# A change to a kernel

A Trainium2 kernel in raw Bass. Each change is traced through the code before it is run; then its result is given, and at the end why.

## The inputs

From the reference program:

~~~python
D_MODEL = 1024
BATCH = 1
SEQ = 512
DEPTH = 1
DEC_BATCH = 1
DEC_SEQ = 1024
PAST_LEN = 128
RMS_EPS = 1e-6
ATT_HEADS = 4
ATT_QK_DIM = 64
ATT_V_DIM = 2 * ATT_QK_DIM
ATT_WIDTH = ATT_HEADS * ATT_V_DIM
ROPE_DIM = ATT_QK_DIM // 4
ROPE_THETA = 500000.0
Q_BLOCK = 128
SSM_HEADS = 8
SSM_HEAD_DIM = 64
SSM_WIDTH = SSM_HEADS * SSM_HEAD_DIM
SSM_GROUPS = 2
SSM_STATE = 128
CONV_WIDTH = 5
CHUNK = 128
DT_MIN = 0.001
DT_MAX = 0.1
MIX_WIDTH = ATT_WIDTH + SSM_WIDTH
Q_COLS = ATT_HEADS * 2 * ATT_QK_DIM
K_COLS = ATT_HEADS * 2 * ATT_QK_DIM
V_COLS = ATT_WIDTH
Z_COLS = SSM_WIDTH
XBC_COLS = SSM_WIDTH + 2 * SSM_GROUPS * SSM_STATE
DT_COLS = 2 * SSM_HEADS
IN_COLS = Q_COLS + K_COLS + V_COLS + Z_COLS + XBC_COLS + DT_COLS
IN_SPLITS = (Q_COLS, Q_COLS + K_COLS, Q_COLS + K_COLS + V_COLS,
             Q_COLS + K_COLS + V_COLS + Z_COLS,
             Q_COLS + K_COLS + V_COLS + Z_COLS + XBC_COLS)
N_EXPERTS = 16
EXPERT_FF = 1024
CAPACITY_FACTOR = 2
~~~

The reference program's inputs, by name, type and shape:

~~~text
x_prompt: float32 [1, 512, 1024]
x_sample: float32 [1, 1024, 1024]
norm1_g: float32 [1, 1024]
w_in: float32 [1, 1024, 3088]
lam_qk: float32 [1, 4, 64]
attn_sub_g: float32 [1, 128]
conv_w: float32 [1, 5, 1024]
conv_b: float32 [1, 1024]
dt_bias: float32 [1, 2, 8]
a_log: float32 [1, 2, 8]
d_skip: float32 [1, 8]
ssm_norm_g: float32 [1, 512]
w_out: float32 [1, 1024, 1024]
norm2_g: float32 [1, 1024]
w_router: float32 [1, 1024, 16]
w_gate: float32 [1, 16, 1024, 1024]
w_up: float32 [1, 16, 1024, 1024]
w_down: float32 [1, 16, 1024, 1024]
final_g: float32 [1024]
~~~

## The kernel

This version passes the check below. Parts that the changes do not touch are left out, as marked.

~~~python
from contextlib import ExitStack
import concourse.bass as bass
from concourse import mybir
ALU = mybir.AluOpType
ACT = mybir.ActivationFunctionType
AX = mybir.AxisListType
F32 = mybir.dt.float32
F32R = mybir.dt.float32r
BF16 = mybir.dt.bfloat16
U32 = mybir.dt.uint32
P = 128
D = 1024
KT = D // P
CW = 256
BLK = 512
TPB = BLK // P
EPS = 1e-6
LAM_INIT = 0.2
HEADS = 4
SH = 8
NE = 16
NM = 25
NCH = 13
NR = 13
SEQS = [(0, 8, (0, 1), 128), (8, 4, (2,), 64)]
NT = 12
FIRST_CHUNK = {0: 0, 1: 13, 2: 30}
FIRST_OUT_CHUNK = (26, 43)
MOE_CHUNK = 47
ECH = 12
TILES = 20
TOK = 192
PAR = {}
# ... lines 34 to 38 left out
NPAR = _at
CST = {n: (i * P, i * P + P) for i, n in enumerate(("ident", "cum_f", "cum_b", "neg_f", "neg_b", "rot", "ones"))}
NCST = P * len(CST)
class Order:
    def __init__(self, engine, sem):
        self.engine, self.sem, self.n = engine, sem, 0
    def step(self, ins):
        self.n += 1
        ins.then_inc(self.sem, 1)
    def wait(self):
        self.engine.wait_ge(self.sem, self.n)
    def link(self, ins):
        self.step(ins)
        self.wait()
def hybrid_encoder(nc, x, w_in, w_out, w_moe, params, consts, rope, gains, y):
    ctx = ExitStack()
    KB = 1024
    base = 16640
    def at(name, kb, shape, dt=F32):
        return nc.alloc_sbuf_tensor_at(name, shape, dt, offset=base + int(kb * KB) // 32 * 32)
    def sem(name):
        return ctx.enter_context(nc.semaphore(name))
    with ctx:
# ... lines 62 to 69 left out
        LX = 1028
        xbc = at("xbc", 128, [P, 8, LX])
        S0 = 160.25
# ... lines 73 to 106 left out
        xe_s = at("xe_s", 48, [P, D])
        xe_p = at("xe_p", 52, [P, D])
        xT = at("xT", 56, [P, KT, 2 * TOK], F32R)
        hid = at("hid", 68, [P, KT, 2 * TOK], F32R)
# ... lines 111 to 115 left out
        ye_p = at("ye_p", 92, [64, D])
        tp = at("tp", 96, [64, 2, 2 * CW])
# ... lines 118 to 120 left out
        old = (MOE_CHUNK % 2, 1 - MOE_CHUNK % 2)
        moe_raw = [wraw[:, old[0], :], wraw[:, old[1], :], wraw_x[:, 0, :], wraw_x[:, 1, :]]
        moe_hi = [whi[:, old[0]], whi[:, old[1]], whi_x[:, 0], whi_x[:, 1]]
        moe_lo = [wlo[:, old[0]], wlo[:, old[1]], wlo_x[:, 0], wlo_x[:, 1]]
        down_hi, down_lo = (whi, whi_x), (wlo, wlo_x)
        moe_src = [8 + old[j - 8] if j in (8, 9) else j for j in range(ECH)]
        yin = at("yin", 100, [P, 4, D])
        yout = at("yout", 116, [P, 3, D])
        gain = at("gain", 184.5, [P, D])
        junk = at("junk", 188.5, [P, D], BF16)
        osq = at("osq", 188.5, [P, 512])
        cst = at("cst", 190.5, [P, NCST])
        par = at("par", 194, [P, NPAR])
        o = 194 + NPAR * 4 / KB + 0.1
        small = at("small", o, [P, 8, NT])
# ... lines 136 to 146 left out
        gate_s = at("gate_s", o + 2.4, [P, NE])
        gate_p = at("gate_p", o + 2.5, [64, NE])
        idx_s = at("idx_s", o + 2.6, [P, NE], U32)
        idx_p = at("idx_p", o + 2.7, [64, NE], U32)
        gcur_s = at("gcur_s", o + 2.8, [P, 1])
        gcur_p = at("gcur_p", o + 2.85, [64, 1])
        gi_s = at("gi_s", o + 2.9, [P, 1], U32)
        gi_p = at("gi_p", o + 2.95, [64, 1], U32)
        si_s = at("si_s", o + 3.0, [P, 1], U32)
        si_p = at("si_p", o + 3.05, [64, 1], U32)
        pmark2 = at("pmark2", o + 3.3, [1, 8])
        pmark = at("pmark", o + 3.2, [1, 8])
        mark = at("mark", o + 3.1, [1, 16])
        mark2 = at("mark2", o + 4.7, [1, 16])
        psum = ctx.enter_context(nc.psum_tensor("psum", [P, 8 * 512], F32))
        pb = [psum[:, i * 512:(i + 1) * 512] for i in range(8)]
        z_dram = nc.dram_tensor("z_scratch", (3, P, 4, BLK), F32).ap()
        h2_dram = nc.dram_tensor("h2_scratch", (NT * P, D), F32).ap()
        acc_dram = nc.dram_tensor("acc_scratch", (NT * P, D), F32).ap()
        def c(name):
            a, b = CST[name]
            return cst[:, a:b]
        def p_(name, i=None, n=None):
            a, b = PAR[name]
            return par[:, a:b] if i is None else par[:, a + i:a + i + (n or 1)]
        ident = c("ident")
        cst_in, par_in = sem("cst_in"), sem("par_in")
        gain_in = sem("gain_in")
# ... lines 175 to 179 left out
        w_hi_done, w_lo_done = sem("w_hi_done"), sem("w_lo_done")
# ... lines 181 to 217 left out
        xs_in, xp_in = sem("xs_in"), sem("xp_in")
        xturn, xhi_done, xlo_done = sem("xturn"), sem("xhi_done"), sem("xlo_done")
        tile_done, red_done, silu_done, hm_done = sem("tile_done"), sem("red_done"), sem("silu_done"), sem("hm_done")
        hhi_done, hlo_done = sem("hhi_done"), sem("hlo_done")
        ys_done, tp_done, yp_done = sem("ys_done"), sem("tp_done"), sem("yp_done")
        sc_s, sc_p = sem("sc_s"), sem("sc_p")
        y_in = [sem(f"y_in{i}") for i in range(4)]
        fss, fms, frms, fy = sem("fss"), sem("fms"), sem("frms"), sem("fy")
        y_out = [sem(f"y_out{i}") for i in range(3)]
        half_added, adds_done, scattered = sem("half_added"), sem("adds_done"), sem("scattered")
        block = ctx.enter_context(nc.Block())
        def block_tile(b):
            return {0: 0, 1: TPB, 2: 0}[b]
        def chunk_used(eng, g):
            if g < 0:
                return
            for s in (1, 0):
                if g >= FIRST_OUT_CHUNK[s] and (s == 1 or g < FIRST_CHUNK[2]):
                    nt = SEQS[s][1]
                    done = 4 * SEQS[0][1] if s else 0
                    eng.wait_ge(op_done, done + nt * (g - FIRST_OUT_CHUNK[s] + 1))
                    return
            b = max(b for b in range(3) if g >= FIRST_CHUNK[b])
            eng.wait_ge(col_done, NM * b + min(2 * (g - FIRST_CHUNK[b] + 1), NM))
        def turn_bank(t, q):
            return pb[(6, 4)[t % 2] + q]
        def down_banks(half):
            return (pb[4], pb[5]) if half == 0 else (pb[2], pb[3])
        def turned(kk):
            return pb[6 + kk % 2].rearrange("p (k n) -> p k n", k=2)[:, :, 0:TOK]
        def used(j):
            return 2 * (j + 1) if j < 8 else 16 + 2 * ((j - 8) // 2 + 1)
        def row_bank(n):
            return pb[(2, 3, 6, 7)[n % 4]]
        Q_PIECES = ((0, 0), (0, 1), (1, 1), (1, 0))
        def q_pieces(u):
            return (Q_PIECES[0:1], Q_PIECES[1:2], Q_PIECES[2:4], ())[u % 4]
        def k_pieces(u, nt):
            return [c_ for c_ in range(2) if u % nt == nt // 2 - 2 + c_]
        def phase(eng, n, but=None):
            for s in (phase_act, phase_dve, phase_pool):
                if s is not but:
                    eng.wait_ge(s, n)
        @block.sync
        def _(sp):
            sp.dma_start(cst[:, :], consts).then_inc(cst_in, 16)
            sp.dma_start(par[:, :], params).then_inc(par_in, 16)
            def load(g, src):
                if g >= 2:
                    sp.wait_ge(w_lo_done, g - 1)
                sp.dma_start(wraw[:, g % 2, :], src).then_inc(raw_in[g % 2], 16)
            sp.wait_ge(xin_in[1], 16)
            for s, (_, _, blocks, _) in enumerate(SEQS):
                for b in blocks:
                    for j in range(NCH):
                        load(FIRST_CHUNK[b] + j, w_in[j])
                for j in range(4):
                    load(FIRST_OUT_CHUNK[s] + j, w_out[j])
            load(MOE_CHUNK, w_moe[0])
            load(MOE_CHUNK + 1, w_moe[1])
            phase(sp, 13)
            for i in (2, 3):
                sp.dma_start(moe_raw[i], w_moe[i]).then_inc(moe_raw_in[i][0], 16)
            def load_moe(e, j):
                sp.wait_ge(w_lo_done, e * ECH + (MOE_CHUNK + j + 1))
                i = ECH * ((j + 4) // ECH) + moe_src[(j + 4) % ECH]
                sp.dma_start(moe_raw[j % 4], w_moe[bass.ds(e * ECH + i, 1), :, :].rearrange("a p n -> (a p) n")
                             ).then_inc(moe_raw_in[j % 4][0], 16)
            with sp.Fori(0, NE - 1) as e:
                for j in range(ECH):
                    load_moe(e, j)
            for j in range(ECH - 4):
                sp.wait_ge(w_lo_done, (NE - 1) * ECH + MOE_CHUNK + j + 1)
                sp.dma_start(moe_raw[j % 4], w_moe[(NE - 1) * ECH + moe_src[j + 4]]).then_inc(moe_raw_in[j % 4][0], 16)
            sp.wait_ge(sc_s, 16 * NE)
            sp.wait_ge(sc_p, 16 * NE)
            for t in range(NT + 3):
                if t < NT:
                    if t >= 4:
                        sp.wait_ge(fy, t - 3)
                    sp.dma_start(yin[:, t % 4, :], acc_dram[t * P:(t + 1) * P, :]).then_inc(y_in[t % 4], 16)
                if t >= 3:
                    i = t - 3
                    sp.wait_ge(fy, i + 1)
                    sp.dma_start(y[i * P:(i + 1) * P, :], yout[:, i % 3, :]).then_inc(y_out[i % 3], 16)
            for i in range(3):
                sp.wait_ge(y_out[i], 16 * (NT // 3))
        @block.gpsimd
        def _(pool):
            own = Order(pool, own_pool)
            def load_tile(t):
                if t >= 2:
                    pool.wait_ge(h_turned, 2 * (t - 1))
                pool.dma_start(xin[:, t % 2, :], x[t * P:(t + 1) * P, :]).then_inc(xin_in[t % 2], 16)
            load_tile(0)
            load_tile(1)
            pool.dma_start(gain[:, :], gains[0]).then_inc(gain_in, 16)
            for s, (t0, nt, blocks, cap) in enumerate(SEQS):
                ph = 7 * s
                L = nt * P
# ... lines 318 to 444 left out
            phase(pool, 14, phase_pool)
            def gather(e1, first=False):
                if not first:
                    pool.wait_ge(adds_done, e1 * 2 - 1)
                pool.wait_ge(idx_ready, e1 + 1)
                pool.tensor_tensor(pmark[:, 0:1], pmark[:, 1:2], pmark[:, 2:3], ALU.add).then_inc(adds_done, 1)
                pool.indirect_dma_start(out=xe_s[:, :], out_offset=None, in_=h2_dram,
                                        in_offset=bass.IndirectOffsetOnAxis(ap=gi_s[:, 0:1], axis=0)
                                        ).then_inc(xs_in, 16)
                pool.indirect_dma_start(out=xe_p[0:64, :], out_offset=None, in_=h2_dram,
                                        in_offset=bass.IndirectOffsetOnAxis(ap=gi_p[:, 0:1], axis=0)
                                        ).then_inc(xp_in, 16)
            def expert(e, last):
                if not last:
                    pool.wait_ge(xturn, (e + 1) * 4)
                    gather(e + 1)
                pool.wait_ge(cur_ready, e + 1)
                pool.wait_ge(ys_done, e * 2 + 3)
                pool.wait_ge(yp_done, e * 2 + 2)
                pool.wait_ge(adds_done, e * 2 + (1 if last else 2))
                pool.tensor_tensor(pmark[:, 0:1], pmark[:, 1:2], pmark[:, 2:3], ALU.add).then_inc(adds_done, 1)
                pool.indirect_dma_start(out=acc_dram, in_=ye_s[:, :], in_offset=None, compute_op=ALU.add,
                                        out_offset=bass.IndirectOffsetOnAxis(ap=si_s[:, 0:1], axis=0)
                                        ).then_inc(sc_s, 16)
                pool.indirect_dma_start(out=acc_dram, in_=ye_p[:, :], in_offset=None, compute_op=ALU.add,
                                        out_offset=bass.IndirectOffsetOnAxis(ap=si_p[:, 0:1], axis=0)
                                        ).then_inc(sc_p, 16)
                pool.wait_ge(sc_s, e * 16 + 16)
                pool.wait_ge(sc_p, e * 16 + 16)
                pool.wait_ge(scattered, e + 1)
                pool.tensor_tensor(pmark[:, 3:4], pmark[:, 1:2], pmark[:, 2:3], ALU.add).then_inc(scattered, 1)
            pool.memset(pmark[:, :], 0.0).then_inc(own_pool, 1)
            pool.memset(pmark2[:, :], 0.0).then_inc(scattered, 1)
            own.n += 1
            own.wait()
            gather(0, True)
            pool.dma_start(gain[:, :], gains[2]).then_inc(gain_in, 16)
            with pool.Fori(0, NE - 1) as e:
                expert(e, False)
            expert(NE - 1, True)
        @block.scalar
        def _(act):
            own = Order(act, own_act)
            tables = []
            def split(g):
                act.wait_ge(raw_in[g % 2], 16 * (g // 2 + 1))
                chunk_used(act, g - 2)
                act.activation(whi[:, g % 2, :, :], wraw[:, g % 2, :].rearrange("p (k n) -> p k n", k=KT), ACT.Copy
                               ).then_inc(w_hi_done, 1)
            def rms(t):
                act.wait_ge(xin_in[t % 2], 16 * (t // 2 + 1))
                act.activation(junk[:, :], xin[:, t % 2, :], ACT.Square, accum_out=small[:, 0, t:t + 1]
                               ).then_inc(ss_done, 1)
                act.wait_ge(ms_done, t + 1)
                act.activation(small[:, 2, t:t + 1], small[:, 1, t:t + 1], ACT.Sqrt).then_inc(rms_done, 1)
# ... lines 500 to 506 left out
            def end():
                act.activation(mark[0:1, 4:5], mark[0:1, 5:6], ACT.Copy).then_inc(phase_act, 1)
            def use_table(function):
                tables.append(function)
                act.activation(mark2[0:1, len(tables):len(tables) + 1], mark2[0:1, 0:1], function)
# ... lines 512 to 529 left out
            for s, (t0, nt, blocks, cap) in enumerate(SEQS):
                ph = 7 * s
                L = nt * P
# ... lines 533 to 592 left out
                for u in range(4 * nt + 2):
                    U = 4 * t0 + u
# ... lines 595 to 604 left out
                    if u >= 2:
                        w = u - 2
                        W = 4 * t0 + w
# ... lines 608 to 728 left out
                end()
            phase(act, 14, phase_act)
            def turned_out(n, pairs):
                for kk in pairs:
                    act.wait_ge(xturn, n * 4 + kk + 1)
                    act.activation(xT[:, 2 * kk:2 * kk + 2, 0:TOK], turned(kk), ACT.Copy).then_inc(xhi_done, 1)
            def expert(e, last):
                act.activation(mark2[0:1, 15:16], mark2[0:1, 0:1], ACT.Silu)
                for j in range(ECH):
                    if not (last and j >= ECH - 2):
                        i = j + 2
                        landed, before = moe_raw_in[i % 4]
                        act.wait_ge(landed, e * (16 * ECH // 4) + 16 * (before + i // 4 + 1))
                        act.wait_ge(tile_done, e * TILES + 2 + (used(j - 2) if j >= 2 else 0))
                        act.activation(moe_hi[i % 4], moe_raw[i % 4].rearrange("p (k n) -> p k n", k=KT), ACT.Copy
                                       ).then_inc(w_hi_done, 1)
                    if j < 8 and j % 2:
                        for ft in range(2):
                            act.wait_ge(red_done, e * 16 + 4 + 2 * (j - 1) + ft + 1)
                            act.wait_ge(hm_done, e * 8 + 2 + j - 1)
                            act.activation(sg[:, ft, :], gr[:, ft, :], ACT.Silu).then_inc(silu_done, 1)
                    if j in (2, 4, 6, 7):
                        f0 = j - 2 if j < 7 else 6
                        for ft in range(2):
                            act.wait_ge(hm_done, e * 8 + 2 + f0 + ft + 1)
                            act.activation(hid[:, f0 + ft, 0:TOK], hm[:, ft, :], ACT.Copy).then_inc(hhi_done, 1)
                    if j == 7 and not last:
                        turned_out(e + 1, (0, 1))
                    if j in (9, 11):
                        half = (j - 9) // 2
                        bank_s, bank_p = down_banks(half)
                        act.wait_ge(tile_done, e * TILES + 2 + used(j))
                        if half == 0:
                            act.wait_ge(cur_ready, e + 1)
                        act.activation(tp[:, half, :], bank_p[64:P, :], ACT.Copy).then_inc(tp_done, 1)
                        act.activation(ye_s[:, half * BLK:(half + 1) * BLK], bank_s, ACT.Copy,
                                       scale=gcur_s[:, 0:1]).then_inc(ys_done, 1)
                    if j == 9 and not last:
                        turned_out(e + 1, (2, 3))
            split(MOE_CHUNK + 1)
            turned_out(0, range(4))
            with act.Fori(0, NE - 1) as e:
                expert(e, False)
            expert(NE - 1, True)
            use_table(ACT.Sqrt)
            for t in range(NT + 1):
                if t < NT:
                    act.wait_ge(y_in[t % 4], 16 * (t // 4 + 1))
                    if t:
                        act.wait_ge(fss, t)
                    act.activation(junk[:, :], yin[:, t % 4, :], ACT.Square, accum_out=small[:, 0, t:t + 1]
                                   ).then_inc(fss, 1)
                if t >= 1:
                    act.wait_ge(fms, t)
                    act.activation(small[:, 2, t - 1:t], small[:, 1, t - 1:t], ACT.Sqrt).then_inc(frms, 1)
        @block.vector
        def _(dve):
            own = Order(dve, own_dve)
            tt, ts, stt = dve.tensor_tensor, dve.tensor_scalar, dve.scalar_tensor_tensor
            def split(g):
                dve.wait_ge(w_hi_done, g + 1)
                tt(wlo[:, g % 2, :, :], wraw[:, g % 2, :].rearrange("p (k n) -> p k n", k=KT),
                   whi[:, g % 2, :, :].bitcast(F32), ALU.subtract).then_inc(w_lo_done, 1)
            def end():
                dve.memset(mark[0:1, 8:9], 0.0).then_inc(phase_dve, 1)
            def normed(t):
                dve.wait_ge(ss_done, t + 1)
                ts(small[:, 1, t:t + 1], small[:, 0, t:t + 1], 1.0 / D, EPS, ALU.mult, ALU.add).then_inc(ms_done, 1)
                dve.wait_ge(rms_done, t + 1)
                own.link(dve.reciprocal(small[:, 3, t:t + 1], small[:, 2, t:t + 1]))
                stt(out=xin[:, t % 2, :], in0=xin[:, t % 2, :], scalar=small[:, 3, t:t + 1], in1=gain[:, :],
                    op0=ALU.mult, op1=ALU.mult).then_inc(hn_done, 1)
            def tokens_lo(t):
                for q in range(2):
                    dve.wait_ge(ht_hi_done, 2 * t + q + 1)
                    at_ = (slice(None), slice(4 * q, 4 * q + 4), slice(t % TPB * P, t % TPB * P + P))
                    tt(ht_lo[at_], turn_bank(t, q).rearrange("p (k n) -> p k n", k=4),
                       ht_hi[at_].bitcast(F32), ALU.subtract).then_inc(ht_lo_done, 1)
            def choose(s, n):
                L, o_ = SEQS[s][1] * P, 128 * s + 8 * n
                tv, ti = topv[:, o_:o_ + 8], topi[:, o_:o_ + 8]
                own.link(dve.max(tv, affT[:, 0:L]))
                own.link(dve.max_index(ti, tv, affT[:, 0:L]))
                own.link(dve.match_replace(affT[:, 0:L], tv, affT[:, 0:L], -1.0))
            def chosen(s):
                cols = slice(128 * s, 128 * s + SEQS[s][3])
                own.link(dve.tensor_copy(topf[:, cols], topi[:, cols]))
                own.link(ts(topf[:, cols], topf[:, cols], float(SEQS[s][0] * P), None, ALU.add))
# ... lines 817 to 832 left out
            for s, (t0, nt, blocks, cap) in enumerate(SEQS):
                ph = 7 * s
                L = nt * P
# ... lines 836 to 904 left out
                W = 16 * nt
                sl = slice(0, W)
                def rep(ap):
                    return ap.unsqueeze(1).to_broadcast([P, nt, 16])
                def grid(i):
                    return dts[:, i, sl].rearrange("p (t n) -> p t n", n=16)
# ... lines 911 to 929 left out
                def weights(w):
                    W = 4 * t0 + w
# ... lines 932 to 956 left out
                for u in range(4 * nt + 2):
                    U = 4 * t0 + u
# ... lines 959 to 1142 left out
            def next_indices(e1):
                dve.tensor_copy(gi_s[:, :], idx_s[:, bass.ds(e1, 1)])
                dve.tensor_copy(gi_p[:, :], idx_p[:, bass.ds(e1, 1)]).then_inc(idx_ready, 1)
            def turned_out(n, pairs):
                for kk in pairs:
                    dve.wait_ge(xhi_done, n * 4 + kk + 1)
                    tt(xT[:, 2 * kk:2 * kk + 2, TOK:2 * TOK],
                       turned(kk), xT[:, 2 * kk:2 * kk + 2, 0:TOK].bitcast(F32), ALU.subtract).then_inc(xlo_done, 1)
            def expert(e, last):
                for j in range(ECH):
                    if j == 0 and not last:
                        dve.wait_ge(xs_in, e * 16 + 16)
                        dve.wait_ge(xp_in, e * 16 + 16)
                        next_indices(e + 1)
                    if j == 7:
                        dve.wait_ge(scattered, e + 1)
                        dve.wait_ge(ys_done, e * 2 + 1)
                        dve.tensor_copy(gcur_s[:, :], gate_s[:, bass.ds(e, 1)])
                        dve.tensor_copy(gcur_p[:, :], gate_p[:, bass.ds(e, 1)])
                        dve.tensor_copy(si_s[:, :], idx_s[:, bass.ds(e, 1)])
                        dve.tensor_copy(si_p[:, :], idx_p[:, bass.ds(e, 1)]).then_inc(cur_ready, 1)
                    if not (last and j >= ECH - 2):
                        i = j + 2
                        dve.wait_ge(w_hi_done, e * ECH + MOE_CHUNK + i + 1)
                        tt(moe_lo[i % 4], moe_raw[i % 4].rearrange("p (k n) -> p k n", k=KT),
                           moe_hi[i % 4].bitcast(F32), ALU.subtract).then_inc(w_lo_done, 1)
                    if j < 8:
                        for ft in range(2):
                            dve.wait_ge(tile_done, e * TILES + 2 + 2 * j + ft + 1)
                            dve.tensor_reduce((ur if j % 2 else gr)[:, ft, :],
                                              pb[2 * (j % 2) + ft][:, 0:2 * TOK].rearrange("p (a n) -> p n a", a=2),
                                              AX.X, ALU.add).then_inc(red_done, 1)
                    if j < 8 and j % 2:
                        for ft in range(2):
                            dve.wait_ge(silu_done, e * 8 + (j - 1) + ft + 1)
                            dve.wait_ge(red_done, e * 16 + 4 + 2 * j + ft + 1)
                            if j > 1:
                                dve.wait_ge(hlo_done, e * 8 + (j - 3) + ft + 1)
                            tt(hm[:, ft, :], sg[:, ft, :], ur[:, ft, :], ALU.mult).then_inc(hm_done, 1)
                    if j in (2, 4, 6, 7):
                        for ft in range(2):
                            f = (j - 2 if j < 7 else 6) + ft
                            dve.wait_ge(hhi_done, e * 8 + f + 1)
                            tt(hid[:, f, 256:384], hm[:, ft, 0:P], hid[:, f, 0:P].bitcast(F32), ALU.subtract)
                            tt(hid[:, f, 192:256], hm[:, ft, P:TOK], hid[:, f, P:TOK].bitcast(F32), ALU.subtract
                               ).then_inc(hlo_done, 1)
                    if j == 7 and not last:
                        turned_out(e + 1, (0, 1))
                    if j in (9, 11):
                        half = (j - 9) // 2
                        dve.wait_ge(tp_done, e * 2 + half + 1)
                        a = ye_p[:, half * BLK:(half + 1) * BLK]
                        tt(a, down_banks(half)[1][0:64, :], tp[:, half, :], ALU.add).then_inc(half_added, 1)
                        dve.wait_ge(half_added, e * 2 + half + 2)
                        ts(a, a, gcur_p[:, 0:1], None, ALU.mult).then_inc(yp_done, 1)
                    if j == 9 and not last:
                        turned_out(e + 1, (2, 3))
            next_indices(0)
            split(MOE_CHUNK + 1)
            turned_out(0, range(4))
            with dve.Fori(0, NE - 1) as e:
                expert(e, False)
            expert(NE - 1, True)
            dve.wait_ge(gain_in, 16 * 4)
            for i in range(NT + 1):
                if i < NT:
                    dve.wait_ge(fss, i + 1)
                    ts(small[:, 1, i:i + 1], small[:, 0, i:i + 1], 1.0 / D, EPS, ALU.mult, ALU.add).then_inc(fms, 1)
                if i >= 1:
                    t = i - 1
                    dve.wait_ge(frms, t + 1)
                    own.link(dve.reciprocal(small[:, 3, t:t + 1], small[:, 2, t:t + 1]))
                    if t >= 3:
                        dve.wait_ge(y_out[t % 3], 16 * (t // 3))
                    stt(out=yout[:, t % 3, :], in0=yin[:, t % 4, :], scalar=small[:, 3, t:t + 1], in1=gain[:, :],
                        op0=ALU.mult, op1=ALU.mult).then_inc(fy, 1)
        @block.tensor
        def _(pe):
            mm = pe.matmul
            pe.wait_ge(cst_in, 16)
            pe.wait_ge(par_in, 16)
            def split3(out, wh, wl, xh, xl, first, final, **kw):
                mm(out, wh, xh, start=first, stop=False, **kw)
                mm(out, wh, xl, start=False, stop=False, **kw)
                return mm(out, wl, xh, start=False, stop=final, **kw)
# ... lines 1228 to 1239 left out
            for s, (t0, nt, blocks, cap) in enumerate(SEQS):
                ph = 7 * s
                L = nt * P
# ... lines 1243 to 1293 left out
                for u in range(4 * nt + 3):
                    U = 4 * t0 + u
# ... lines 1296 to 1496 left out
            def turn(n, pairs):
                pe.wait_ge(xs_in, n * 16 + 16)
                pe.wait_ge(xp_in, n * 16 + 16)
                for kk in pairs:
                    if kk >= 2:
                        pe.wait_ge(xlo_done, n * 4 + kk - 1)
                    for i in range(2):
                        k = 2 * kk + i
                        bank = pb[6 + kk % 2]
                        pe.transpose(bank[:, 2 * i * P:(2 * i + 1) * P], xe_s[:, k * P:(k + 1) * P], ident)
                        last = pe.transpose(bank[:, (2 * i + 1) * P:(2 * i + 2) * P], xe_p[:, k * P:(k + 1) * P],
                                            ident)
                    last.then_inc(xturn, 1)
            def expert(e, last_one):
                pe.wait_ge(xlo_done, e * 4 + 4)
                for j in range(8):
                    hi, lo = moe_hi[j % 4], moe_lo[j % 4]
                    pe.wait_ge(w_lo_done, e * ECH + MOE_CHUNK + j + 1)
                    if j == 1:
                        pe.wait_ge(ys_done, e * 2 + 1)
                        pe.wait_ge(half_added, e * 2 + 1)
                    for ft in range(2):
                        q = 2 * j + ft
                        pe.wait_ge(red_done, e * 16 + q + 1)
                        bank = pb[2 * (j % 2) + ft]
                        cols = slice(ft * P, (ft + 1) * P)
                        for k in range(KT):
                            mm(bank[:, 0:2 * TOK], hi[:, k, cols], xT[:, k, :], start=(k == 0), stop=False)
                            last = mm(bank[:, 0:TOK], lo[:, k, cols], xT[:, k, 0:TOK], start=False,
                                      stop=(k == KT - 1))
                        last.then_inc(tile_done, 1)
                if not last_one:
                    turn(e + 1, (0, 1))
                pe.wait_ge(hlo_done, e * 8 + 6)
                pe.wait_ge(red_done, e * 16 + 20)
                for half in range(2):
                    hi, lo = down_hi[half], down_lo[half]
                    bank_s, bank_p = down_banks(half)
                    pe.wait_ge(w_lo_done, e * ECH + MOE_CHUNK + 10 + 2 * half)
                    for k in range(KT):
                        if half == 0 and k == 6:
                            pe.wait_ge(hlo_done, e * 8 + 8)
                        last = split3(bank_s, hid[:, k, 0:P], hid[:, k, 256:384], hi[:, :, k, :], lo[:, :, k, :],
                                      k == 0, k == KT - 1)
                    last.then_inc(tile_done, 1)
                    for k in range(KT):
                        mm(bank_p, hid[:, k, P:256], hi[:, :, k, :], start=(k == 0), stop=False)
                        last = mm(bank_p, hid[:, k, P:256], lo[:, :, k, :], start=False, stop=(k == KT - 1))
                    last.then_inc(tile_done, 1)
                    if half == 0 and not last_one:
                        turn(e + 1, (2, 3))
            turn(0, range(4))
            with pe.Fori(0, NE - 1) as e:
                expert(e, False)
            expert(NE - 1, True)
def _chunks(w, cols):
    import numpy as np
    return np.stack([np.ascontiguousarray(w[:, c0:c0 + 256].reshape(8, 128, 256).transpose(1, 0, 2)).reshape(128, 2048)
                     for c0 in cols])
def _shape_constants():
    import numpy as np
# ... lines 1558 to 1566 left out
    for half in (0, 64):
# ... lines 1568 to 1577 left out
def kernel(x_prompt, x_sample, norm1_g, w_in, lam_qk, attn_sub_g, conv_w, conv_b, dt_bias, a_log, d_skip, ssm_norm_g,
# ... lines 1579 to 1583 left out
    A = np.asarray
# ... lines 1585 to 1588 left out
    cols = [0, 256, 512, 768]
# ... lines 1590 to 1606 left out
    args = [nc.dram_tensor(k, a.shape, _mybir.dt.from_np(a.dtype), kind="ExternalInput").ap()
            for k, a in arrays.items()]
    args.append(nc.dram_tensor("y", x.shape, _mybir.dt.float32, kind="ExternalOutput").ap())
# ... lines 1610 to 1614 left out
~~~

## The check

Each version is built for the chip and then run in the instruction-level simulator with its race detector on. The run must end, and the outputs must be finite and agree with the reference within bounds. A version can fail by a data race, a semaphore race, a deadlock, NaN or inf, wrong values, a read of memory that it has not written, or a refusal by the build. The simulator fills memory that was never written with NaN and refuses most reads of bytes that still belong to an earlier tile.

## Change 1, to the kernel above

~~~diff
--- before.py
+++ after.py
@@ -124,8 +124,9 @@
         moe_lo = [wlo[:, old[0]], wlo[:, old[1]], wlo_x[:, 0], wlo_x[:, 1]]
         down_hi, down_lo = (whi, whi_x), (wlo, wlo_x)
         moe_src = [8 + old[j - 8] if j in (8, 9) else j for j in range(ECH)]
-        yin = at("yin", 100, [P, 4, D])
-        yout = at("yout", 116, [P, 3, D])
+        fin = at("fin", 100, [P, 7, D])
+        fix_s = at("fix_s", S0 + 16, [P, D])
+        fix_p = at("fix_p", S0 + 20, [64, D])
         gain = at("gain", 184.5, [P, D])
         junk = at("junk", 188.5, [P, D], BF16)
         osq = at("osq", 188.5, [P, 512])
@@ -158,6 +159,8 @@
         pmark = at("pmark", o + 3.2, [1, 8])
         mark = at("mark", o + 3.1, [1, 16])
         mark2 = at("mark2", o + 4.7, [1, 16])
+        fi_s = at("fi_s", o + 4.8, [P, 1], U32)
+        fi_p = at("fi_p", o + 4.85, [64, 1], U32)
         psum = ctx.enter_context(nc.psum_tensor("psum", [P, 8 * 512], F32))
         pb = [psum[:, i * 512:(i + 1) * 512] for i in range(8)]
         z_dram = nc.dram_tensor("z_scratch", (3, P, 4, BLK), F32).ap()
@@ -221,9 +224,13 @@
         hhi_done, hlo_done = sem("hhi_done"), sem("hlo_done")
         ys_done, tp_done, yp_done = sem("ys_done"), sem("tp_done"), sem("yp_done")
         sc_s, sc_p = sem("sc_s"), sem("sc_p")
-        y_in = [sem(f"y_in{i}") for i in range(4)]
+        y_in = [sem(f"y_in{i}") for i in range(6)]
         fss, fms, frms, fy = sem("fss"), sem("fms"), sem("frms"), sem("fy")
-        y_out = [sem(f"y_out{i}") for i in range(3)]
+        y_out = [sem(f"y_out{i}") for i in range(6)]
+        fix_in, fixed, fix_out = sem("fix_in"), sem("fixed"), sem("fix_out")
+        end_in, end_s, end_p, end_done, end_out = (sem("end_in"), sem("end_s"), sem("end_p"), sem("end_done"),
+                                                   sem("end_out"))
+        fix_index = sem("fix_index")
         half_added, adds_done, scattered = sem("half_added"), sem("adds_done"), sem("scattered")
         block = ctx.enter_context(nc.Block())
         def block_tile(b):
@@ -249,6 +256,12 @@
             return 2 * (j + 1) if j < 8 else 16 + 2 * ((j - 8) // 2 + 1)
         def row_bank(n):
             return pb[(2, 3, 6, 7)[n % 4]]
+        def final_tile(t):
+            if t < 7:
+                return fin[:, t, :]
+            return moe_raw[(t - 7) // 2][:, D * ((t - 7) % 2):D * ((t - 7) % 2 + 1)]
+        def chunk_split(eng, e, j):
+            eng.wait_ge(w_lo_done, e * ECH + MOE_CHUNK + j + 1)
         Q_PIECES = ((0, 0), (0, 1), (1, 1), (1, 0))
         def q_pieces(u):
             return (Q_PIECES[0:1], Q_PIECES[1:2], Q_PIECES[2:4], ())[u % 4]
@@ -289,19 +302,6 @@
             for j in range(ECH - 4):
                 sp.wait_ge(w_lo_done, (NE - 1) * ECH + MOE_CHUNK + j + 1)
                 sp.dma_start(moe_raw[j % 4], w_moe[(NE - 1) * ECH + moe_src[j + 4]]).then_inc(moe_raw_in[j % 4][0], 16)
-            sp.wait_ge(sc_s, 16 * NE)
-            sp.wait_ge(sc_p, 16 * NE)
-            for t in range(NT + 3):
-                if t < NT:
-                    if t >= 4:
-                        sp.wait_ge(fy, t - 3)
-                    sp.dma_start(yin[:, t % 4, :], acc_dram[t * P:(t + 1) * P, :]).then_inc(y_in[t % 4], 16)
-                if t >= 3:
-                    i = t - 3
-                    sp.wait_ge(fy, i + 1)
-                    sp.dma_start(y[i * P:(i + 1) * P, :], yout[:, i % 3, :]).then_inc(y_out[i % 3], 16)
-            for i in range(3):
-                sp.wait_ge(y_out[i], 16 * (NT // 3))
         @block.gpsimd
         def _(pool):
             own = Order(pool, own_pool)
@@ -454,14 +454,27 @@
                 pool.indirect_dma_start(out=xe_p[0:64, :], out_offset=None, in_=h2_dram,
                                         in_offset=bass.IndirectOffsetOnAxis(ap=gi_p[:, 0:1], axis=0)
                                         ).then_inc(xp_in, 16)
-            def expert(e, last):
-                if not last:
-                    pool.wait_ge(xturn, (e + 1) * 4)
-                    gather(e + 1)
+            def load_final(t):
+                if t >= 6:
+                    pool.wait_ge(fss, t - 5 + (2 if t >= 13 else 0))
+                pool.dma_start(final_tile(t), acc_dram[t * P:(t + 1) * P, :]).then_inc(y_in[t % 6], 16)
+            def store_final(t):
+                pool.wait_ge(fy, t + 1)
+                if t >= 6:
+                    pool.wait_ge(y_out[t % 6], 16)
+                pool.dma_start(y[t * P:(t + 1) * P, :], final_tile(t)).then_inc(y_out[t % 6], 16)
+            def expert(e, loads=()):
+                pool.wait_ge(xturn, (e + 1) * 4)
+                gather(e + 1)
+                for t, j in enumerate(loads):
+                    chunk_split(pool, e, j)
+                    load_final(t)
                 pool.wait_ge(cur_ready, e + 1)
                 pool.wait_ge(ys_done, e * 2 + 3)
                 pool.wait_ge(yp_done, e * 2 + 2)
-                pool.wait_ge(adds_done, e * 2 + (1 if last else 2))
+                pool.wait_ge(adds_done, e * 2 + 2)
+                for i in range(6 if loads else 0):
+                    pool.wait_ge(y_in[i], 32 if i == 0 else 16)
                 pool.tensor_tensor(pmark[:, 0:1], pmark[:, 1:2], pmark[:, 2:3], ALU.add).then_inc(adds_done, 1)
                 pool.indirect_dma_start(out=acc_dram, in_=ye_s[:, :], in_offset=None, compute_op=ALU.add,
                                         out_offset=bass.IndirectOffsetOnAxis(ap=si_s[:, 0:1], axis=0)
@@ -479,9 +492,50 @@
             own.wait()
             gather(0, True)
             pool.dma_start(gain[:, :], gains[2]).then_inc(gain_in, 16)
-            with pool.Fori(0, NE - 1) as e:
-                expert(e, False)
-            expert(NE - 1, True)
+            with pool.Fori(0, NE - 2) as e:
+                expert(e)
+            expert(NE - 2, (5, 6, 7, 9, 10, 11, 11))
+            last = NE - 1
+            def rows_at(ap):
+                return bass.IndirectOffsetOnAxis(ap=ap[:, 0:1], axis=0)
+            pool.indirect_dma_start(out=fix_s[:, :], out_offset=None, in_=acc_dram, in_offset=rows_at(si_s)
+                                    ).then_inc(fix_in, 16)
+            pool.indirect_dma_start(out=fix_p[:, :], out_offset=None, in_=acc_dram, in_offset=rows_at(si_p)
+                                    ).then_inc(fix_in, 16)
+            pool.wait_ge(xturn, 4 * NE)
+            pool.indirect_dma_start(out=xe_s[:, :], out_offset=None, in_=acc_dram, in_offset=rows_at(gi_s)
+                                    ).then_inc(end_in, 16)
+            pool.indirect_dma_start(out=xe_p[0:64, :], out_offset=None, in_=acc_dram, in_offset=rows_at(gi_p)
+                                    ).then_inc(end_in, 16)
+            for t in range(4):
+                store_final(t)
+            chunk_split(pool, last, 8)
+            load_final(7)
+            load_final(8)
+            store_final(4)
+            chunk_split(pool, last, 9)
+            load_final(9)
+            load_final(10)
+            store_final(5)
+            chunk_split(pool, last, 10)
+            load_final(11)
+            for t in range(6, NT):
+                store_final(t)
+            for i in range(6):
+                pool.wait_ge(y_out[i], 32)
+            pool.wait_ge(fixed, 2)
+            pool.indirect_dma_start(out=y, in_=fix_s[:, :], in_offset=None, out_offset=rows_at(fi_s)
+                                    ).then_inc(fix_out, 16)
+            pool.indirect_dma_start(out=y, in_=fix_p[:, :], in_offset=None, out_offset=rows_at(fi_p)
+                                    ).then_inc(fix_out, 16)
+            pool.wait_ge(fix_out, 32)
+            pool.wait_ge(end_done, 1)
+            pool.indirect_dma_start(out=y, in_=xe_p[0:64, :], in_offset=None, out_offset=rows_at(gi_p)
+                                    ).then_inc(end_out, 16)
+            pool.wait_ge(end_done, 2)
+            pool.indirect_dma_start(out=y, in_=xe_s[:, :], in_offset=None, out_offset=rows_at(gi_s)
+                                    ).then_inc(end_out, 16)
+            pool.wait_ge(end_out, 32)
         @block.scalar
         def _(act):
             own = Order(act, own_act)
@@ -732,7 +786,33 @@
                 for kk in pairs:
                     act.wait_ge(xturn, n * 4 + kk + 1)
                     act.activation(xT[:, 2 * kk:2 * kk + 2, 0:TOK], turned(kk), ACT.Copy).then_inc(xhi_done, 1)
-            def expert(e, last):
+            squares_at = {(NE - 2, 7): (0,), (NE - 2, 8): (1,), (NE - 2, 9): (2,), (NE - 2, 11): (3,),
+                          (NE - 1, 0): (4, 5), (NE - 1, 1): (6,), (NE - 1, 6): (12,), (NE - 1, 7): (13,),
+                          (NE - 1, 8): (7, 8), (NE - 1, 9): (9, 10)}
+            squared = []
+            def final_square(n):
+                if n < NT:
+                    act.wait_ge(y_in[n % 6], 16 * (n // 6 + 1))
+                    src, out = final_tile(n), small[:, 0, n:n + 1]
+                elif n < 14:
+                    act.wait_ge(fix_in, 32)
+                    src, out = ((fix_s[:, :], small[:, 4, 0:1]), (fix_p[:, :], small[0:64, 4, 1:2]))[n - 12]
+                else:
+                    half, i = (0, 0, 1, 1)[n - 14], (0, 1, 1, 0)[n - 14]
+                    cols = slice(half * BLK, (half + 1) * BLK)
+                    act.wait_ge((end_s, end_p)[i], half + 1)
+                    src, out = ((xe_s[:, cols], small[:, 4, 2 + half:3 + half]),
+                                (xe_p[0:64, cols], small[0:64, 4, 4 + half:5 + half]))[i]
+                if squared:
+                    act.wait_ge(fss, len(squared))
+                squared.append(n)
+                shape = src.shape
+                act.activation(junk[0:shape[0], 0:shape[1]], src, ACT.Square, accum_out=out).then_inc(fss, 1)
+            def end_roots(n):
+                act.wait_ge(fms, 3 + n)
+                rows, col = ((slice(0, 64), 5), (slice(0, P), 3))[n]
+                act.activation(small[rows, 6, col:col + 1], small[rows, 5, col:col + 1], ACT.Sqrt).then_inc(frms, 1)
+            def expert(e, last, unrolled=True):
                 act.activation(mark2[0:1, 15:16], mark2[0:1, 0:1], ACT.Silu)
                 for j in range(ECH):
                     if not (last and j >= ECH - 2):
@@ -754,7 +834,30 @@
                             act.activation(hid[:, f0 + ft, 0:TOK], hm[:, ft, :], ACT.Copy).then_inc(hhi_done, 1)
                     if j == 7 and not last:
                         turned_out(e + 1, (0, 1))
-                    if j in (9, 11):
+                    for n in squares_at.get((e, j), ()) if unrolled else ():
+                        final_square(n)
+                    if unrolled and (e, j) == (NE - 1, 2):
+                        act.wait_ge(fms, 1)
+                        act.activation(small[:, 2, 0:7], small[:, 1, 0:7], ACT.Sqrt).then_inc(frms, 1)
+                        act.activation(mark2[0:1, 14:15], mark2[0:1, 0:1], ACT.Silu)
+                    if last and j == 8:
+                        act.activation(mark2[0:1, 13:14], mark2[0:1, 0:1], ACT.Sqrt)
+                    if j in (9, 11) and last:
+                        half = (j - 9) // 2
+                        act.wait_ge(tile_done, e * TILES + 2 + 16 + (2 if half == 0 else 3))
+                        act.activation(tp[:, half, :], down_banks(half)[1][64:P, :], ACT.Copy).then_inc(tp_done, 1)
+                        for n in ((14, 15, 11), (16, 17))[half]:
+                            if n == 17:
+                                end_roots(0)
+                            final_square(n)
+                        if half == 0:
+                            act.wait_ge(fms, 2)
+                            act.activation(small[:, 2, 7:NT], small[:, 1, 7:NT], ACT.Sqrt).then_inc(frms, 1)
+                            act.activation(small[:, 6, 0:1], small[:, 5, 0:1], ACT.Sqrt).then_inc(frms, 1)
+                            act.activation(small[0:64, 6, 1:2], small[0:64, 5, 1:2], ACT.Sqrt).then_inc(frms, 1)
+                        else:
+                            end_roots(1)
+                    elif j in (9, 11):
                         half = (j - 9) // 2
                         bank_s, bank_p = down_banks(half)
                         act.wait_ge(tile_done, e * TILES + 2 + used(j))
@@ -767,20 +870,10 @@
                         turned_out(e + 1, (2, 3))
             split(MOE_CHUNK + 1)
             turned_out(0, range(4))
-            with act.Fori(0, NE - 1) as e:
-                expert(e, False)
+            with act.Fori(0, NE - 2) as e:
+                expert(e, False, False)
+            expert(NE - 2, False)
             expert(NE - 1, True)
-            use_table(ACT.Sqrt)
-            for t in range(NT + 1):
-                if t < NT:
-                    act.wait_ge(y_in[t % 4], 16 * (t // 4 + 1))
-                    if t:
-                        act.wait_ge(fss, t)
-                    act.activation(junk[:, :], yin[:, t % 4, :], ACT.Square, accum_out=small[:, 0, t:t + 1]
-                                   ).then_inc(fss, 1)
-                if t >= 1:
-                    act.wait_ge(fms, t)
-                    act.activation(small[:, 2, t - 1:t], small[:, 1, t - 1:t], ACT.Sqrt).then_inc(frms, 1)
         @block.vector
         def _(dve):
             own = Order(dve, own_dve)
@@ -1154,7 +1247,11 @@
                         dve.wait_ge(xs_in, e * 16 + 16)
                         dve.wait_ge(xp_in, e * 16 + 16)
                         next_indices(e + 1)
-                    if j == 7:
+                    if j == 7 and last:
+                        dve.wait_ge(ys_done, e * 2 + 1)
+                        dve.tensor_copy(gcur_s[:, :], gate_s[:, e:e + 1])
+                        own.link(dve.tensor_copy(gcur_p[:, :], gate_p[:, e:e + 1]))
+                    elif j == 7:
                         dve.wait_ge(scattered, e + 1)
                         dve.wait_ge(ys_done, e * 2 + 1)
                         dve.tensor_copy(gcur_s[:, :], gate_s[:, bass.ds(e, 1)])
@@ -1188,7 +1285,49 @@
                                ).then_inc(hlo_done, 1)
                     if j == 7 and not last:
                         turned_out(e + 1, (0, 1))
-                    if j in (9, 11):
+                    if last and j == 2:
+                        dve.wait_ge(fss, 7)
+                        ts(small[:, 1, 0:7], small[:, 0, 0:7], 1.0 / D, EPS, ALU.mult, ALU.add).then_inc(fms, 1)
+                    if last and j == 3:
+                        dve.tensor_copy(fi_s[:, :], idx_s[:, NE - 2:NE - 1])
+                        own.link(dve.tensor_copy(fi_p[:, :], idx_p[:, NE - 2:NE - 1]))
+                        dve.wait_ge(frms, 1)
+                        own.link(dve.reciprocal(small[:, 3, 0:7], small[:, 2, 0:7]))
+                    if last and 3 <= j < 9:
+                        for t in (j - 3,) if j < 8 else (5, 6):
+                            final_norm(t)
+                    if j in (9, 11) and last:
+                        half = (j - 9) // 2
+                        for i in (0, 1) if half == 0 else (1, 0):
+                            end_half(e, half, i)
+                        if half == 0:
+                            dve.wait_ge(fss, 16)
+                            own.step(ts(small[:, 5, 2:3], small[:, 4, 2:3], 1.0 / D, EPS, ALU.mult, ALU.add))
+                            own.step(ts(small[0:64, 5, 4:5], small[0:64, 4, 4:5], 1.0 / D, EPS, ALU.mult, ALU.add))
+                            ts(small[:, 5, 0:1], small[:, 4, 0:1], 1.0 / D, EPS, ALU.mult, ALU.add)
+                            ts(small[0:64, 5, 1:2], small[0:64, 4, 1:2], 1.0 / D, EPS, ALU.mult, ALU.add)
+                            dve.wait_ge(fss, 14 + 2 + 1)
+                            ts(small[:, 1, 7:NT], small[:, 0, 7:NT], 1.0 / D, EPS, ALU.mult, ALU.add).then_inc(fms, 1)
+                            dve.wait_ge(frms, 4)
+                            own.step(dve.reciprocal(small[:, 3, 7:NT], small[:, 2, 7:NT]))
+                            own.step(dve.reciprocal(small[:, 7, 0:1], small[:, 6, 0:1]))
+                            own.link(dve.reciprocal(small[0:64, 7, 1:2], small[0:64, 6, 1:2]))
+                            for t in range(7, NT):
+                                final_norm(t)
+                            for rows, a, col in ((P, fix_s, 0), (64, fix_p, 1)):
+                                stt(out=a[:, :], in0=a[:, :], scalar=small[0:rows, 7, col:col + 1],
+                                    in1=gain[0:rows, :], op0=ALU.mult, op1=ALU.mult).then_inc(fixed, 1)
+                        else:
+                            for n, (rows, a, col) in enumerate(((64, xe_p, 5), (P, xe_s, 3))):
+                                dve.wait_ge(fss, 18 + n)
+                                stt(out=small[0:rows, 5, col:col + 1], in0=small[0:rows, 4, col:col + 1],
+                                    scalar=1.0 / D, in1=small[0:rows, 5, col - 1:col], op0=ALU.mult, op1=ALU.add
+                                    ).then_inc(fms, 1)
+                                dve.wait_ge(frms, 5 + n)
+                                own.link(dve.reciprocal(small[0:rows, 7, col:col + 1], small[0:rows, 6, col:col + 1]))
+                                stt(out=a[0:rows, :], in0=a[0:rows, :], scalar=small[0:rows, 7, col:col + 1],
+                                    in1=gain[0:rows, :], op0=ALU.mult, op1=ALU.mult).then_inc(end_done, 1)
+                    elif j in (9, 11):
                         half = (j - 9) // 2
                         dve.wait_ge(tp_done, e * 2 + half + 1)
                         a = ye_p[:, half * BLK:(half + 1) * BLK]
@@ -1197,25 +1336,30 @@
                         ts(a, a, gcur_p[:, 0:1], None, ALU.mult).then_inc(yp_done, 1)
                     if j == 9 and not last:
                         turned_out(e + 1, (2, 3))
+            def final_norm(t):
+                stt(out=final_tile(t), in0=final_tile(t), scalar=small[:, 3, t:t + 1], in1=gain[:, :],
+                    op0=ALU.mult, op1=ALU.mult).then_inc(fy, 1)
+            def end_half(e, half, i):
+                bank_s, bank_p = down_banks(half)
+                cols = slice(half * BLK, (half + 1) * BLK)
+                dve.wait_ge(end_in, 32)
+                if i == 0:
+                    dve.wait_ge(tile_done, e * TILES + 2 + 16 + (1 if half == 0 else 4))
+                    stt(out=xe_s[:, cols], in0=bank_s, scalar=gcur_s[:, 0:1], in1=xe_s[:, cols],
+                        op0=ALU.mult, op1=ALU.add).then_inc(end_s, 1)
+                else:
+                    dve.wait_ge(tp_done, e * 2 + half + 1)
+                    own.link(tt(ye_p[:, cols], bank_p[0:64, :], tp[:, half, :], ALU.add))
+                    stt(out=xe_p[0:64, cols], in0=ye_p[:, cols], scalar=gcur_p[:, 0:1], in1=xe_p[0:64, cols],
+                        op0=ALU.mult, op1=ALU.add).then_inc(end_p, 1)
             next_indices(0)
             split(MOE_CHUNK + 1)
             turned_out(0, range(4))
-            with dve.Fori(0, NE - 1) as e:
+            with dve.Fori(0, NE - 2) as e:
                 expert(e, False)
+            dve.wait_ge(gain_in, 16 * 4)
+            expert(NE - 2, False)
             expert(NE - 1, True)
-            dve.wait_ge(gain_in, 16 * 4)
-            for i in range(NT + 1):
-                if i < NT:
-                    dve.wait_ge(fss, i + 1)
-                    ts(small[:, 1, i:i + 1], small[:, 0, i:i + 1], 1.0 / D, EPS, ALU.mult, ALU.add).then_inc(fms, 1)
-                if i >= 1:
-                    t = i - 1
-                    dve.wait_ge(frms, t + 1)
-                    own.link(dve.reciprocal(small[:, 3, t:t + 1], small[:, 2, t:t + 1]))
-                    if t >= 3:
-                        dve.wait_ge(y_out[t % 3], 16 * (t // 3))
-                    stt(out=yout[:, t % 3, :], in0=yin[:, t % 4, :], scalar=small[:, 3, t:t + 1], in1=gain[:, :],
-                        op0=ALU.mult, op1=ALU.mult).then_inc(fy, 1)
         @block.tensor
         def _(pe):
             mm = pe.matmul
@@ -1533,21 +1677,30 @@
                     hi, lo = down_hi[half], down_lo[half]
                     bank_s, bank_p = down_banks(half)
                     pe.wait_ge(w_lo_done, e * ECH + MOE_CHUNK + 10 + 2 * half)
-                    for k in range(KT):
-                        if half == 0 and k == 6:
-                            pe.wait_ge(hlo_done, e * 8 + 8)
-                        last = split3(bank_s, hid[:, k, 0:P], hid[:, k, 256:384], hi[:, :, k, :], lo[:, :, k, :],
-                                      k == 0, k == KT - 1)
-                    last.then_inc(tile_done, 1)
-                    for k in range(KT):
-                        mm(bank_p, hid[:, k, P:256], hi[:, :, k, :], start=(k == 0), stop=False)
-                        last = mm(bank_p, hid[:, k, P:256], lo[:, :, k, :], start=False, stop=(k == KT - 1))
-                    last.then_inc(tile_done, 1)
+                    def down_sample():
+                        for k in range(KT):
+                            if half == 0 and k == 6:
+                                pe.wait_ge(hlo_done, e * 8 + 8)
+                            last = split3(bank_s, hid[:, k, 0:P], hid[:, k, 256:384], hi[:, :, k, :], lo[:, :, k, :],
+                                          k == 0, k == KT - 1)
+                        last.then_inc(tile_done, 1)
+                    def down_prompt():
+                        for k in range(KT):
+                            mm(bank_p, hid[:, k, P:256], hi[:, :, k, :], start=(k == 0), stop=False)
+                            last = mm(bank_p, hid[:, k, P:256], lo[:, :, k, :], start=False, stop=(k == KT - 1))
+                        last.then_inc(tile_done, 1)
+                    if last_one and half:
+                        down_prompt()
+                        down_sample()
+                    else:
+                        down_sample()
+                        down_prompt()
                     if half == 0 and not last_one:
                         turn(e + 1, (2, 3))
             turn(0, range(4))
-            with pe.Fori(0, NE - 1) as e:
+            with pe.Fori(0, NE - 2) as e:
                 expert(e, False)
+            expert(NE - 2, False)
             expert(NE - 1, True)
 def _chunks(w, cols):
     import numpy as np
~~~

### Trace

1. Hunks in order.
- Buffers: `yin`/`yout` become `fin` [P,7,D] at 100 KB; `fix_s`, `fix_p` at S0+16 and S0+20; `fi_s`, `fi_p` at o+4.8 and o+4.85.
- Semaphores: six `y_in`, six `y_out`, plus `fix_in`, `fixed`, `fix_out`, `end_*`, `fix_index`.
- Helpers `final_tile`, `chunk_split`.
- SP: final load/store loop removed.
- Pool: `load_final`, `store_final`, `expert(e, loads)`, loop to NE-2, then fix/end gathers, stores and scatters to `y`.
- ACT: `squares_at`, `final_square`, `end_roots`, a changed tail for the last expert; old final loop removed.
- DVE: last-expert branches at j=2, 3, 3..8, 7, 9, 11; `final_norm`, `end_half`; old final loop removed.
- PE: `down_sample`/`down_prompt`, swapped for the last half; loop to NE-2.

2. Space. `fin` is 7*4 = 28 KB, 100 to 128, exactly the old `yin` (16) plus `yout` (12). `fix_s` runs 176.25 to 180.25, `fix_p` 180.25 to 184.25, and `gain` starts at 184.5. `mark2` is 64 bytes at o+4.7, ending near o+4.76, below `fi_s`. The other users of 100..128 and of 176..184 are in lines left out, so nothing is claimed about them.

3. Do early loads see a consistent `acc_dram`? Each `expert(e)` on Pool ends with `pool.wait_ge(sc_s, e * 16 + 16)` and the same on `sc_p`, so the scatters of NE-3 have landed before expert NE-2 starts loading. Tiles 0..6 are loaded, then `pool.wait_ge(y_in[i], 32 if i == 0 else 16)` precedes the NE-2 scatter. The DMA page makes the full count the proof of landing. Tiles 7..11 load after that scatter. Rows of NE-2 are redone through `fix_*`, and rows of NE-1 through `xe_*`. All plain stores are waited (`y_out[i], 32`), then the fix scatters, then `fix_out, 32`, then the end scatters. The order closes.

4. Loads and `y_in`. `load_final(6)` reuses y_in[0] and waits fss >= 1, which is the square of tile 0. Tile 7 waits 2, tile 11 waits 6. The first seven squares are in order 0..6, so each waits for the reader of the earlier count. Tiles 7, 8 go to moe_raw[0], last read by chunk 8; `chunk_split(pool, last, 8)` waits for the lo half of that chunk, itself after the hi half. Tiles 9, 10 go to moe_raw[1] after chunk 9, tile 11 to moe_raw[2] after chunk 10. All closed by those waits.

5. Does Pool's new in-order list stall anybody before the tail? `store_final(3)` needs fy 4, given by DVE at last j=6 (`final_norm(3)`). Chunk 8's lo comes at DVE j=6, so loads 7, 8 follow and ACT's squares at j=8 can go. `store_final(4)` needs fy 5 (DVE j=7), then chunk 9 (DVE j=7), loads 9, 10 for ACT j=9. `store_final(5)` needs fy 6 (DVE j=8), then chunk 10 (DVE j=8), load 11. None of these waits on ACT's tail. No cycle up to here.

6. Other last-expert counts. PE gives tile_done for half 0 sample at +17 and prompt at +18, and for half 1 prompt at +19 and sample at +20. ACT waits 18 and 19 for `tp`, DVE 17 and 20 for `bank_s`. They match the swapped order. `frms`: one root at j=2, then three at half 0 gives 4, matching `dve.wait_ge(frms, 4)`; the end roots give 5 and 6, matching `5 + n`. `fms`: 1 at j=2, 2 at half 0, then 3 and 4, matching `3 + n`.

7. Now `fss`, the count of squares. Every `final_square` adds one. From `squares_at`:
- (NE-2,7): 0 gives 1; (NE-2,8): 1 gives 2; (NE-2,9): 2 gives 3; (NE-2,11): 3 gives 4.
- (NE-1,0): 4, 5 gives 6; (NE-1,1): 6 gives 7. DVE's `wait_ge(fss, 7)` at j=2 agrees.
- (NE-1,6): 12 gives 8; (NE-1,7): 13 gives 9.
- (NE-1,8): 7, 8 gives 11; (NE-1,9): 9, 10 gives 13.
- half 0: `(14, 15, 11)` gives 14, 15, 16.
- half 1: `(16, 17)` gives 17 and 18.
The total is 18 = 12 tiles + 2 fix + 4 end halves.

8. What does DVE wait for at half 0? First `dve.wait_ge(fss, 16)`: met after the square of tile 11. Then two steps and two `ts` without increments. Then `dve.wait_ge(fss, 14 + 2 + 1)`, which is 17. Only after it comes the `ts(small[:, 1, 7:NT] ...)` with `.then_inc(fms, 1)`, the second `fms`.

9. Can ACT deliver the 17th square? After 14, 15, 11 in half 0 ACT executes `act.wait_ge(fms, 2)`. The 17th square, n=16, stands at j=11, behind that wait in ACT's own stream. At this point fms is 1, from j=2. DVE waits for fss 17 with fss at 16; ACT waits for fms 2 with fms at 1. Each holds the only increment that the other needs.

10. Could `fss` start at 1 through an omitted line? In the version before, ACT used `act.wait_ge(fss, t)` before the square of t, and DVE `fss, i + 1` before reading statistic i. Those mean a start of 0; a start of 1 would let DVE read `small` before its square was done. The new `fss, 7` at j=2 and `act.wait_ge(fss, len(squared))` use the same base. The Fori instances pass `unrolled=False`, so they add no squares.

11. Does the second half support the reading? It waits `fss, 18 + n`, so 18 and 19. With 18 squares in all, 19 is never reached. `end_roots(0)`, which stands before the 18th square, needs fms 3, which itself needs fss 18. This is a second cycle of the same off-by-one, hidden behind the first.

12. Consequences elsewhere: tiles 7..11 are never normalised, so Pool stops at `store_final(7)` on fy 8. PE can run out its stream, since its last waits are on chunks and `hlo_done`. SP has ended. Nothing else increments `fss` or `fms` in the printed lines.

13. Races before that point. `end_half` reads `xe_s` after `end_in, 32`, and the gathers into it follow `xturn, 4 * NE`, after the last transpose reading it. `gi_s`/`gi_p` stay at NE-1, because the last expert calls no `next_indices`. `si_s` stays at NE-2, because the last j=7 branch does not write it. `fi_s` is written at last j=3, linked, and used by Pool after `fixed, 2`. These closed on the printed lines.

14. Weighing: the one fault found is certain on every schedule, since both engines issue in order. DVE is forecast to stand at fss 17 and ACT at fms 2 in last expert, j=9. A race over the unseen buffers at 100..128 KB is only possible. The forecast is a deadlock.

Verdict before the run: it deadlocks (chance of passing: 3 in 100).

### Result

The version deadlocked.

~~~text
DeadlockException: Deadlock detected!
simulate(): machine quiescent with 20 timeline(s) still parked — deadlock:
  core 0 I-1178: parked on SemWait { wait: SyncWait { sync_type: semaphore, id: 233, ant_name: Some("fy"), wait_mode: sem_ge_imm, wait_value: Some(8), wait_reg: None }, receive_overhead_ns: 8 }
  core 0 I-13633: parked on SemWait { wait: SyncWait { sync_type: semaphore, id: 97, ant_name: Some("barrier_Pool_Activation_PE_DVE_SP_release"), wait_mode: sem_ge_imm, wait_value: Some(1), wait_reg: None }, receive_overhead_ns: 12 }
  core 0 I-13637: parked on SemWait { wait: SyncWait { sync_type: semaphore, id: 97, ant_name: Some("barrier_Pool_Activation_PE_DVE_SP_release"), wait_mode: sem_ge_imm, wait_value: Some(1), wait_reg: None }, receive_overhead_ns: 0 }
  core 0 I-3458: parked on SemWait { wait: SyncWait { sync_type: semaphore, id: 231, ant_name: Some("fms"), wait_mode: sem_ge_imm, wait_value: Some(2), wait_reg: None }, receive_overhead_ns: 8 }
  core 0 I-6156: parked on SemWait { wait: SyncWait { sync_type: semaphore, id: 230, ant_name: Some("fss"), wait_mode: sem_ge_imm, wait_value: Some(17), wait_reg: None }, receive_overhead_ns: 7 }
[cut]
~~~

## Trying a fix

Steps 8 and 9 found it: the printed `fms` 2 is ACT's wait, `fss` 17 DVE's, and `fy` 8 Pool's `store_final(7)`. Step 11's `18 + n` has the same slip. The three DVE counts after square 13 need 15, 16 and `17 + n`.

~~~diff
--- before.py
+++ after.py
@@ -1302,10 +1302,10 @@
                             end_half(e, half, i)
                         if half == 0:
-                            dve.wait_ge(fss, 16)
+                            dve.wait_ge(fss, 15)
                             own.step(ts(small[:, 5, 2:3], small[:, 4, 2:3], 1.0 / D, EPS, ALU.mult, ALU.add))
                             own.step(ts(small[0:64, 5, 4:5], small[0:64, 4, 4:5], 1.0 / D, EPS, ALU.mult, ALU.add))
                             ts(small[:, 5, 0:1], small[:, 4, 0:1], 1.0 / D, EPS, ALU.mult, ALU.add)
                             ts(small[0:64, 5, 1:2], small[0:64, 4, 1:2], 1.0 / D, EPS, ALU.mult, ALU.add)
-                            dve.wait_ge(fss, 14 + 2 + 1)
+                            dve.wait_ge(fss, 16)
                             ts(small[:, 1, 7:NT], small[:, 0, 7:NT], 1.0 / D, EPS, ALU.mult, ALU.add).then_inc(fms, 1)
                             dve.wait_ge(frms, 4)
@@ -1320,5 +1320,5 @@
                         else:
                             for n, (rows, a, col) in enumerate(((64, xe_p, 5), (P, xe_s, 3))):
-                                dve.wait_ge(fss, 18 + n)
+                                dve.wait_ge(fss, 17 + n)
                                 stt(out=small[0:rows, 5, col:col + 1], in0=small[0:rows, 4, col:col + 1],
                                     scalar=1.0 / D, in1=small[0:rows, 5, col - 1:col], op0=ALU.mult, op1=ALU.add
~~~

Squares 14 and 15 make `fss` 15, tile 11 makes 16, and squares 16 and 17 make 17 and 18, so each DVE wait covers its statistic and ACT can supply it. `fms` then reaches 4 and `frms` 6. Lowering the first wait to 15 is safe because the four instructions behind it read only the statistics of squares 12 to 15, which are all done at 15. The stores, scatters and final values had never been reached, and left-out buffers may overlap, so a hidden fault remains possible. Chance of passing: 86 in 100.

The patched version passed the check.

The run confirms that the three counts together let the program end with right values; it tests no hunk alone, and the patched version was not run on a chip. The patch cures the fault and gives up nothing. The sentence that the first count needs 15 is false: ACT can supply 16 before its wait for `fms` at 2, so a first wait at 16 could have stayed. The forecast's "The stores, scatters and final values had never been reached" is false too: Pool stood at `store_final(7)`, past the stores of tiles 0 to 6.

## Why change 1 failed

The rule is the code's arithmetic: where only the other engine raises a count from 0, as ACT does `fss`, a threshold must not exceed the increments that the other engine issues ahead of its first wait for something the waiter gives only after that threshold. Before the change, ACT issued square t, the (t+1)th, ahead of its wait for `fms` at t, and DVE gave that count after `fss` at t.

A chip would hang too: the Trainium skill's page "Debugging Trainium Hangs" lists an unsatisfiable set of semaphore waits as a cause of kernel hangs.

The trace in hindsight. The forecast was right, and steps 7 to 9 decided it. Step 12's stop of Pool is also confirmed. One side statement is false: step 13 says "`fi_s` is written at last j=3, linked", but `own.link` wraps only the `fi_p` copy; the `fi_s` copy carries no increment. It does not touch the cause. Step 11's second fault was never reached by the failing run; the patched version lacks it, since it waits for 17 and 18 out of 18. The pass also settles, for the simulator only, step 2's doubt about left-out users of the bytes at 100 to 128 KB and 176 to 184 KB.

To carry over. When increments from several places in one engine's stream share one counter, number them in that engine's order, and check that each threshold is reached before that engine's first wait for something the waiter gives only after the threshold, and never exceeds the total.
